# Rescheduling the GpSimd work around the end of the mix product: FFN input sums started earlier, some weight-piece sums moved later

A Trainium2 kernel in Tile, reviewed for correctness before it was run.

## The reference

~~~python
import math
import jax, jax.numpy as jnp
from jax import lax
import numpy as np
D_MODEL = 1024
BATCH = 1
SEQ = 512
DEPTH = 1
D_CONV = 1024
CONV_K = 31
D_RNN = 1280
LRU_HEADS = 16
LRU_BLOCK = D_RNN // LRU_HEADS
LRU_CONV_K = 4
LRU_C = 8.0
D_FF = ((int(math.ceil(8 * D_MODEL / 3)) + 255) // 256) * 256
IN_SPLITS = (2 * D_CONV, D_RNN, D_RNN, D_MODEL, D_MODEL)
D_IN = sum(IN_SPLITS)
EPS = 1e-6
kernel_name = "hybrid_conformer_conv_rglru_gated_block"
def rmsnorm(x, g):
    xf = x.astype(jnp.float32)
    y = xf * lax.rsqrt(jnp.mean(xf * xf, axis=-1, keepdims=True) + EPS)
    return (y * g.astype(jnp.float32)).astype(x.dtype)
def layernorm(x, g, b):
    xf = x.astype(jnp.float32)
    mu = jnp.mean(xf, axis=-1, keepdims=True)
    xc = xf - mu
    var = jnp.mean(xc * xc, axis=-1, keepdims=True)
    y = xc * lax.rsqrt(var + EPS) * g.astype(jnp.float32) + b.astype(jnp.float32)
    return y.astype(x.dtype)
def causal_depthwise_conv(u, w, b):
    k, c = w.shape
    u_pad = jnp.pad(u, ((0, 0), (k - 1, 0), (0, 0)))
    y = lax.conv_general_dilated(
        u_pad, w[:, None, :].astype(u.dtype), window_strides=(1,), padding='VALID',
        dimension_numbers=('NWC', 'WIO', 'NWC'), feature_group_count=c)
    return y + b.astype(u.dtype)
def _linear_recurrence_combine(left, right):
    a1, b1 = left
    a2, b2 = right
    return a1 * a2, a2 * b1 + b2
def rg_lru(xb, wa, ba, wx, bx, lam):
    bsz, s, d = xb.shape
    xf = xb.astype(jnp.float32)
    xh = xf.reshape(bsz, s, LRU_HEADS, LRU_BLOCK)
    r = jax.nn.sigmoid(jnp.einsum('bshi,hij->bshj', xh, wa.astype(jnp.float32)).reshape(bsz, s, d)
                       + ba.astype(jnp.float32))
    i = jax.nn.sigmoid(jnp.einsum('bshi,hij->bshj', xh, wx.astype(jnp.float32)).reshape(bsz, s, d)
                       + bx.astype(jnp.float32))
    log_a = -LRU_C * r * jax.nn.softplus(-lam.astype(jnp.float32))
    a = jnp.exp(log_a)
    mult = jnp.sqrt(-jnp.expm1(2.0 * log_a))
    bterm = mult * (i * xf)
    _, h = lax.associative_scan(_linear_recurrence_combine, (a, bterm), axis=1)
    return h.astype(xb.dtype)
def setup_inputs(seed: int = 0) -> dict:
    key = jax.random.key(seed)
    ks = jax.random.split(key, 32)
    f32 = jnp.float32
    L = DEPTH
    def nrm(k, shape, fan_in, scale=1.0):
        return jax.random.normal(k, shape, f32) * (scale * fan_in ** -0.5)
    def small(k, shape, s=0.02):
        return jax.random.normal(k, shape, f32) * s
    x = jax.random.normal(ks[0], (BATCH, SEQ, D_MODEL), f32)
    a0 = jax.random.uniform(ks[16], (L, D_RNN), f32, 0.9, 0.999)
    lru_lambda = jnp.log(a0) - jnp.log1p(-a0)
    return {
        "x": x,
        "norm1_g": 1.0 + small(ks[1], (L, D_MODEL)),
        "w_in": nrm(ks[2], (L, D_MODEL, D_IN), D_MODEL),
        "b_in": small(ks[3], (L, D_IN)),
        "conv_dw_w": nrm(ks[4], (L, CONV_K, D_CONV), CONV_K),
        "conv_dw_b": small(ks[5], (L, D_CONV)),
        "conv_ln_g": 1.0 + small(ks[6], (L, D_CONV)),
        "conv_ln_b": small(ks[7], (L, D_CONV)),
        "conv_w_out": nrm(ks[8], (L, D_CONV, D_MODEL), D_CONV),
        "conv_b_out": small(ks[9], (L, D_MODEL)),
        "lru_conv_w": nrm(ks[10], (L, LRU_CONV_K, D_RNN), LRU_CONV_K),
        "lru_conv_b": small(ks[11], (L, D_RNN)),
        "lru_wa": nrm(ks[12], (L, LRU_HEADS, LRU_BLOCK, LRU_BLOCK), LRU_BLOCK),
        "lru_ba": small(ks[13], (L, D_RNN)),
        "lru_wx": nrm(ks[14], (L, LRU_HEADS, LRU_BLOCK, LRU_BLOCK), LRU_BLOCK),
        "lru_bx": small(ks[15], (L, D_RNN)),
        "lru_lambda": lru_lambda,
        "lru_w_out": nrm(ks[17], (L, D_RNN, D_MODEL), D_RNN),
        "w_mix_out": nrm(ks[18], (L, D_MODEL, D_MODEL), D_MODEL),
        "norm2_g": 1.0 + small(ks[19], (L, D_MODEL)),
        "ffn_w1": nrm(ks[20], (L, D_MODEL, D_FF), D_MODEL),
        "ffn_w3": nrm(ks[21], (L, D_MODEL, D_FF), D_MODEL),
        "ffn_w2": nrm(ks[22], (L, D_FF, D_MODEL), D_FF),
        "norm_f_g": 1.0 + small(ks[23], (D_MODEL,)),
    }
def reference(x, norm1_g, w_in, b_in, conv_dw_w, conv_dw_b, conv_ln_g, conv_ln_b,
              conv_w_out, conv_b_out, lru_conv_w, lru_conv_b, lru_wa, lru_ba, lru_wx,
              lru_bx, lru_lambda, lru_w_out, w_mix_out, norm2_g, ffn_w1, ffn_w3, ffn_w2,
              norm_f_g):
    split_idx = list(np.cumsum(IN_SPLITS)[:-1])
    for l in range(DEPTH):
        h = rmsnorm(x, norm1_g[l])
        z = h @ w_in[l] + b_in[l]
        z_glu, z_rx, z_rg, z_ga, z_gb = jnp.split(z, split_idx, axis=-1)
        u = z_glu[..., :D_CONV] * jax.nn.sigmoid(z_glu[..., D_CONV:])
        u = causal_depthwise_conv(u, conv_dw_w[l], conv_dw_b[l])
        u = jax.nn.silu(layernorm(u, conv_ln_g[l], conv_ln_b[l]))
        y_a = u @ conv_w_out[l] + conv_b_out[l]
        xb = causal_depthwise_conv(z_rx, lru_conv_w[l], lru_conv_b[l])
        hb = rg_lru(xb, lru_wa[l], lru_ba[l], lru_wx[l], lru_bx[l], lru_lambda[l])
        y_b = (hb * jax.nn.gelu(z_rg, approximate=True)) @ lru_w_out[l]
        m = jax.nn.sigmoid(z_ga) * y_a + jax.nn.sigmoid(z_gb) * y_b
        x = x + m @ w_mix_out[l]
        h = rmsnorm(x, norm2_g[l])
        x = x + (jax.nn.silu(h @ ffn_w1[l]) * (h @ ffn_w3[l])) @ ffn_w2[l]
    return rmsnorm(x, norm_f_g)
_drawn_inputs = setup_inputs
def setup_inputs(seed=0):
    import zlib
    import numpy as np
    out = dict(_drawn_inputs(seed))
    spreads = {}
    factors = {'norm1_g': 5.179,
     'b_in': 2.971,
     'conv_dw_b': 16.362,
     'conv_ln_g': 40.078,
     'conv_ln_b': 42.212,
     'conv_b_out': 30.379,
     'lru_conv_b': 11.073,
     'lru_ba': 41.321,
     'lru_bx': 35.742,
     'norm2_g': 16.303,
     'norm_f_g': 24.489}
    for name, (base, spread) in spreads.items():
        noise = np.random.default_rng([zlib.crc32(name.encode()), seed]).standard_normal(out[name].shape)
        drawn = base * np.exp(spread * noise) if base else spread * noise
        out[name] = __import__('jax').numpy.asarray(drawn.astype(out[name].dtype))
    for name, factor in factors.items():
        out[name] = (out[name] * factor).astype(out[name].dtype)
    return out
~~~

## The kernel before

This version passed the check below.

Parts that the change does not touch are left out, as marked.

~~~python
from contextlib import ExitStack, nullcontext
import concourse.bass as bass
import concourse.tile as tile
from concourse import mybir
from concourse.masks import make_identity
from concourse._compat import with_exitstack
F32 = mybir.dt.float32
F32R = mybir.dt.float32r
AF = mybir.ActivationFunctionType
ALU = mybir.AluOpType
P = 128
T = 512
D = 1024
DC = 1024
DR = 1280
DF = 2816
KC = 31
KL = 4
EPS = 1e-6
LRU_C = 8.0
NH, HB = 16, 80
NT = T // P
ND = D // P
NR = DR // P
NF = DF // P
SLOTS, SHORT = 63, 5
RAW = 4
HL = 5
AHEAD = 4
BEHIND = 5
WARM = 12
FEW, MANY = 32, 112
LAG = 12
PIECES = 3
OUT_PIECES = {1: 4, 2: 2, 3: 2, 4: 2, 5: 2, 6: 2, 7: 2, 8: 2, 9: 2, 10: 1}
SEVEN = (2, 3, 4, 5, 6, 7, 8, 9, 10)
SUMS_AT, SUMS_STEP, SUMS_LAG, STORE_LAG = 4, 3, 2, 5
SUMS_DENSE = 34
F_MIX, OUT_MIX, LATE_LAG = 4, 1, 8
KEPT = {3: 1, 4: 2, 5: 3, 6: 4, 7: 5, 8: 6, 9: 7, 10: 7}
ROWS = [
# ... lines 42 to 65 left out
def tile_block(ctx, tc, a, out):
    nc = tc.nc
    pool = lambda name, bufs, **k: ctx.enter_context(tc.tile_pool(name=name, bufs=bufs, **k))
# ... lines 69 to 74 left out
    def tiles(tag, bufs):
        p_ = pool(tag, bufs)
        return lambda name, dtype=F32: p_.tile([P, T], dtype, tag=tag, name=name)
# ... lines 78 to 80 left out
    def bank(name):
        return psum.tile([P, T], F32, tag="mm", name=name)
    def bank2(name):
        return psum2.tile([P, T], F32, tag="cv", name=name)
    vec, act, pe, pool_e = nc.vector, nc.scalar, nc.tensor, nc.gpsimd
    newest = {}
    def sub(eng, o, x, y):
        return eng.tensor_tensor(out=o, in0=x, in1=y, op=ALU.subtract)
    def split_to(h, l, full, eng, copy=act.copy):
        copy(h, full)
        last = sub(eng, l, full, h.bitcast(F32))
        if eng is pool_e:
            newest["sub"] = last.ins
        return h, l
    def split(name, full, eng, p_=None, copy=act.copy):
        p_ = p_ or pairt(name)
        return split_to(*p_, full, eng, copy)
# ... lines 98 to 100 left out
    loaded_raw = {}
    def wchunk(key, src, kt, cols, where="hl", lo=pool_e, after=None):
        chunks.append((key, src, kt, cols, where, lo, after))
    def load_chunk(i):
        key, src, kt, cols = chunks[i][:4]
        raw = raws.tile([P, 1024], F32, tag="raw", name=f"raw_{key}")
# ... lines 107 to 111 left out
    def emit_chunk():
# ... lines 113 to 119 left out
        if where == "hl":
            hl = hls.tile([P, 2, 1024], F32R, tag="hl", name=f"hl_{key}")
# ... lines 122 to 140 left out
    GLU, RX, RG, GA, GB = 0, 16, 26, 36, 44
# ... lines 142 to 158 left out
    ORDER = """u0 u1 rx0 rx1 gb0 rx2 u2 g0 rx3 gb1 g1 u3 rx4 g2 gb2 r0 r1 u4 g3 rx5 rg0 g4 rx6 rg1 u5 r2 r3 g5 rx7
        gb3 rg2 rx8 g6 rg3 u6 r4 r5 rx9 g7 gb4 rg4 u7 g8 r6 r7 rg5 gb5 g9 rg6 gb6 r8 r9 rg7 gb7 ga0 rg8 ga1 rg9
        ga2 ga3 ga4 ga5 ga6 ga7""".split()
    ORDER = [(t.rstrip("0123456789"), int(t.lstrip("abcdefghijklmnopqrstuvwxyz"))) for t in ORDER]
# ... lines 163 to 177 left out
    dram = ctx.enter_context(tc.tile_pool(name="dram", bufs=1, space=bass.MemoryType.DRAM))
    IN_PLACE = ("t2", "t1", "t4", "t3")
    class Quartered:
        def __init__(self, name, w, kh, lo, parts=(), step=None):
# ... lines 182 to 185 left out
            self.all_sums = [dram.tile([P, 4, T], F32, tag=f"{name}t_{k}", name=f"{name}t_{k}") for k in range(kh)]
            self.sums = {(n, k): self.all_sums[k][:, i, :] for i, n in enumerate(IN_PLACE) if n not in parts for k in range(kh)}
            self.at = {}
            def quarter(n, k):
# ... lines 190 to 192 left out
                return w[:, self.tile(k, i), h * T : (h + 1) * T]
# ... lines 194 to 207 left out
        def order(self):
            return [self.tile(k, i) for k in range(self.kh) for i in range(2)]
# ... lines 210 to 222 left out
        def make_sums(self, k):
            q = [raws.tile([P, 1024], F32, tag="raw", name=f"{self.name}ws{k}_{i}") for i in range(2)]
            for i, v in enumerate(q):
                nc.sync.dma_start(v, self.w[:, self.tile(k, i), :])
# ... lines 227 to 243 left out
    KF = NF // 2
    f_sums = {k: dram.tile([P, 2, 2, 1024], F32, tag=f"fs{k}", name=f"fs{k}") for k in SEVEN}
# ... lines 246 to 268 left out
    def piece_load(name, halves):
        raw = wsums.tile([P, 1024], F32, tag="wsum", name=f"fws{name}")
        for h, src in enumerate(halves):
            nc.sync.dma_start(raw[:, h * T : h * T + T].rearrange("p (e n) -> p e n", e=2), src)
        return raw
    def piece_sums(raw, dest, eng):
        if dest.shape[1] == 2:
            of = raw.rearrange("p (h k e n) -> p h e k n", h=2, k=2, e=2)
# ... lines 277 to 282 left out
        sub(eng, q21, q21, q11)
    def piece_store(raw, dest):
        nc.sync.dma_start(dest, raw.rearrange("p (m n) -> p m n", m=dest.shape[1]))
    def make_f_sums():
# ... lines 287 to 289 left out
        while todo or sums_due or stores_due:
            if stores_due and (emitted[0] >= stores_due[0][0] or not (todo or sums_due)):
                stores_due.pop(0)[1]()
            if sums_due and n >= sums_due[0][0]:
                sums_due.pop(0)[1]()
            if todo and n >= next_at:
                next_at += SUMS_STEP - (n >= SUMS_DENSE)
                name, halves, dest = todo.pop(0)
                with tc.issue_after(newest["load"]):
                    raw = piece_load(name, halves)
                def sums(raw=raw, dest=dest):
                    with tc.issue_after(newest["sub"]):
                        piece_sums(raw, dest, pool_e)
                    def stores():
                        with tc.issue_after(newest["load"]):
                            piece_store(raw, dest)
                    stores_due.append((emitted[0] + STORE_LAG, stores))
                sums_due.append((n + SUMS_LAG, sums))
            n += 1
            yield
# ... lines 310 to 317 left out
    x2_kept = [[dram.tile([P, T], F32, tag=f"x2k{t}{h}", name=f"x2k{t}{h}") for h in range(2)] for t in range(NT)]
    n_rows = sum(n for _, n in ROWS)
    n_first = ROWS[0][1] + ROWS[1][1]
    par = consts.tile([P, n_rows], F32, name="par")
    row_at = lambda c: (0, c) if c < n_first else (1 + (c - n_first) // P, (c - n_first) % P)
    at, col, parts = 0, {}, []
    for name, n in ROWS:
# ... lines 325 to 328 left out
        while done < n:
            m = min(n - done, P - row_at(at + done)[1])
            parts.append((at + done, m, src[done : done + m, :]))
            done += m
        at += n
    rowt = [longt(f"rows{b}") for b in range(row_at(n_rows - 1)[0] + 1)]
    def load_rows(i):
        lo, m, src = parts[i]
        b, r = row_at(lo)
        nc.sync.dma_start(rowt[b][r : r + m, :P], src)
    x_nat = a["x"].rearrange("b (t p) d -> p (b t) d", p=P)
    xt = [[longt(f"x{t}{h}") for h in range(2)] for t in range(NT)]
    def load_x(t):
        for h in range(2):
            nc.sync.dma_start(xt[t][h], x_nat[:, t, h * T : (h + 1) * T])
    eps_t = consts.tile([P, 1], F32, name="eps_t")
    vec.memset(eps_t, EPS)
    warm = consts.tile([P, 1], F32, name="warm")
    act.activation(warm, eps_t, AF.Sqrt)
    ident = consts.tile([P, P], F32, name="ident")
    make_identity(nc, ident)
    ones = consts.tile([P, P], F32, name="ones")
    vec.memset(ones, 1.0)
    onesr = consts.tile([P, P], F32R, name="onesr")
# ... lines 353 to 381 left out
    stats = consts.tile([P, 3 * NT, 3], F32, name="stats")
    n_stats = [0]
    def rstd_begin(half, junk):
# ... lines 385 to 387 left out
        act.activation(junk, half, AF.Square, accum_out=ss[:, 0:1])
        vec.tensor_scalar(out=ss[:, 0:1], in0=ss[:, 0:1], scalar1=1.0 / D, scalar2=EPS, op0=ALU.mult, op1=ALU.add)
        return ss, r
    def rstd_end(begun, half, junk):
# ... lines 392 to 395 left out
        return r
    def rstd_of(halves, junk, between=None):
        begun = rstd_begin(halves[0], junk[0])
        if between:
            between()
        return rstd_end(begun, halves[1], junk[1])
    def turn_half(name, rows, gname, dest, hf, bk, some=range(ND)):
        cs = slice(hf * 256, hf * 256 + 256)
        for c in some:
            ps = bk[c % len(bk)](f"{name}{hf}{c}")
            for t in range(2):
                src = rows[2 * hf + t][c // 4][:, (c % 4) * P : (c % 4 + 1) * P]
                pe.transpose(ps[:, t * P : (t + 1) * P], src, ident)
            g = pc(gname, c)
            h, l = (v[:, cs] for v in dest[c])
            act.activation(h, ps[:, :256], AF.Copy, scale=g)
            last = vec.scalar_tensor_tensor(out=l, in0=ps[:, :256], scalar=g, in1=h.bitcast(F32), op0=ALU.mult, op1=ALU.subtract)
        return last.ins
    def turn_rows(t, ps):
        for c in range(ND):
            at = 256 * (c // 4) + P * (t % 2)
            pe.transpose(ps[c % 4][:, at : at + P], xt[t][c // 4][:, (c % 4) * P : (c % 4 + 1) * P], ident)
    def turned_parts(hf, ps):
        cs = slice(hf * 256, hf * 256 + 256)
        for c in range(ND):
            g, at = pc("norm1_g", c), 256 * (c // 4)
            p_ = ps[c % 4][:, at : at + 256]
            h, l = (v[:, cs] for v in h1p[c])
            act.activation(h, p_, AF.Copy, scale=g)
            vec.scalar_tensor_tensor(out=l, in0=p_, scalar=g, in1=h.bitcast(F32), op0=ALU.mult, op1=ALU.subtract)
    def parts_of(pair_tiles, cs=slice(0, T)):
        return [(h[:, cs], l[:, cs]) for h, l in pair_tiles]
    h1p = [pairt(f"h1{c}") for c in range(ND)]
    def norm1_rows(t, between=lambda: None):
# ... lines 430 to 435 left out
    HALVES = [slice(0, 256), slice(256, 512)]
    EARLY = 2
    EARLY_IN = [(GLU + j + 8 * o) for j in range(EARLY) for o in range(2)]
    early = []
    def early_mm(i, hf):
        m = EARLY_IN[i]
        if hf == 0:
            early.append((m, w_tiles(f"in{m}", ND, 0), bank(f"z{m}")))
        _, ws, ps = early[i]
        if (i, hf) == (0, 0):
            order = [(m, c) for c in range(5) for m in (0, 1)]
            order += [(2, 0), (2, 1), (0, 5), (1, 5), (2, 2), (2, 3), (0, 6), (1, 6), (2, 4), (2, 5), (0, 7), (2, 6), (2, 7), (1, 7)]
# ... lines 448 to 452 left out
            return
        mm3(ps[:, HALVES[hf]], ws, parts_of(h1p, HALVES[hf]), lo_last=hf == 0)
    ET = mybir.EngineType
    with tc.manual_schedule(engines={ET.PE, ET.Activation, ET.DVE, ET.SP}):
        turned = [bank(f"tx0{q}") for q in range(4)]
        norm1_rows(0)
# ... lines 459 to 475 left out
        for i in range(len(parts)):
            if i not in first:
                load_rows(i)
        turn_rows(3, turned)
# ... lines 480 to 488 left out
    sm = consts.tile([P, 6, NR], F32, name="sm")
# ... lines 490 to 493 left out
    act.activation(e, ab, AF.Exp, scale=-1.0)
    vec.tensor_scalar(out=s, in0=e, scalar1=2.0, scalar2=None, op0=ALU.add)
    vec.reciprocal(s, s)
    vec.tensor_tensor(out=s, in0=s, in1=e, op=ALU.mult)
    vec.tensor_tensor(out=s2, in0=s, in1=s, op=ALU.mult)
    n_terms = 9
    vec.tensor_scalar(out=po, in0=s2, scalar1=1.0 / (2 * n_terms - 1), scalar2=1.0 / (2 * n_terms - 3), op0=ALU.mult, op1=ALU.add)
    for k in range(n_terms - 3, -1, -1):
        vec.tensor_tensor(out=po, in0=po, in1=s2, op=ALU.mult)
        vec.tensor_scalar(out=po, in0=po, scalar1=1.0 / (2 * k + 1), scalar2=None, op0=ALU.add)
    vec.tensor_tensor(out=po, in0=po, in1=s, op=ALU.mult)
    vec.scalar_tensor_tensor(out=c4, in0=po, scalar=2.0, in1=c4, op0=ALU.mult, op1=ALU.add)
    c8 = consts.tile([P, NR], F32, name="c8")
    vec.tensor_scalar(out=c8, in0=c4, scalar1=-LRU_C / 2, scalar2=None, op0=ALU.mult)
    vec.tensor_scalar(out=c4, in0=c4, scalar1=-LRU_C / 4, scalar2=None, op0=ALU.mult)
    bh = consts.tile([P, 2, NR], F32, name="bh")
# ... lines 510 to 514 left out
    def in_mm(m):
        if m in ready:
            return ready.pop(m)
        ws = w_tiles(f"in{m}", ND)
        ps = bank(f"z{m}")
# ... lines 520 to 525 left out
    def beside():
        tot = None
        for c0 in range(0, 8, 2):
            while len(u) < c0 + 2:
                yield
            cs = (c0, c0 + 1)
            acc = {}
            for c in cs:
                acc[c] = bank2(f"cv{c}")
                act.activation(acc[c], u[c], AF.Identity, scale=dw(c, 0), bias=pc("conv_dw_b", c))
            for s in range(1, KC):
                for c in cs:
                    vec.scalar_tensor_tensor(out=acc[c][:, s:], in0=u[c][:, : T - s], scalar=dw(c, s), in1=acc[c][:, s:], op0=ALU.mult, op1=ALU.add)
                    yield
            for c in cs:
                act.copy(u[c], acc[c])
                yield
# ... lines 543 to 549 left out
        def pause(n):
            for _ in range(n):
                yield
        tot = longt("lnmt")
        vec.tensor_tensor(out=tot, in0=uc[0], in1=uc[1], op=ALU.add)
        for c in range(2, 8):
            yield
            vec.tensor_tensor(out=tot, in0=tot, in1=uc[c], op=ALU.add)
        tot = split("lnms", tot, vec)
        yield from pause(LAG)
        mean = column_mean("lnm", tot, 1.0 / DC)
        yield
        tot = longt("lnvt")
        for c in range(8):
            sub(vec, uc[c], uc[c], mean)
# ... lines 565 to 567 left out
            if c:
                vec.tensor_tensor(out=tot, in0=tot, in1=q, op=ALU.add)
                yield
        tot = split("lnvs", tot, vec)
# ... lines 572 to 576 left out
        for c in range(8):
            vec.tensor_tensor(out=uc[c], in0=uc[c], in1=rs, op=ALU.mult)
            yield
            act.activation(uc[c], uc[c], AF.Silu, scale=pc("conv_ln_g", c), bias=pc("conv_ln_b", c))
            un.append(split(f"un{c}", uc[c], vec))
            yield
    side = beside()
    behind = [None, None]
    def run_beside(n):
        with tc.issue_after(behind[0]) if behind[0] else nullcontext():
            for _ in range(n):
                next(side, None)
        behind[0] = behind[1] or behind[0]
    def glu(j):
        pv = in_mm(GLU + j)
# ... lines 592 to 594 left out
        act.activation(sg, pg, AF.Sigmoid, bias=b_in(GLU + 8 + j))
        uj = longt(f"u{j}")
        vec.scalar_tensor_tensor(out=uj, in0=pv, scalar=b_in(GLU + j), in1=sg, op0=ALU.add, op1=ALU.mult)
        u.append(uj)
        run_beside(6 if j else 0)
    xb, xbp = [], []
    def rx(j):
        ps = in_mm(RX + j)
        act.activation(ps, ps, AF.Identity, bias=b_in(RX + j))
        o = longt(f"xb{j}")
        lw = lambda s: pc("lru_conv_w", (KL - 1 - s) * NR + j)
        act.activation(o, ps, AF.Identity, scale=lw(0), bias=pc("lru_conv_b", j))
        for s in range(1, KL):
            vec.scalar_tensor_tensor(out=o[:, s:], in0=ps[:, : T - s], scalar=lw(s), in1=o[:, s:], op0=ALU.mult, op1=ALU.add)
        xb.append(o)
        p_ = pairt(f"xb{j}")
        split(f"xb{j}", o, vec, p_)
        xbp.append(p_)
        ext_in(j)
    ext = {}
    def ext_in(i):
        g5, i5 = i - i % 5, i % 5
        for j5 in range(5):
            for at_, nr, tl, r0 in pieces[j5][1]:
                if tl != i5:
                    continue
                key = g5 + j5
                if key not in ext:
                    ext[key] = pairt(f"ext{key}") if j5 % 2 else (longt(f"ext{key}", F32R),)
                src = [v[r0 : r0 + nr, :].bitcast(F32) for v in xbp[i]]
                places = [(0, at_, 0), (1, at_, 1)] if j5 % 2 else [(0, at_ + FEW * k, k % 2) for k in range(3)]
                for d, at0, k in places:
                    nc.sync.dma_start(ext[key][d][at0 : at0 + nr, :].bitcast(F32), src[k])
    hs = xb
    def gates(j):
# ... lines 630 to 632 left out
        for g in range(2):
# ... lines 634 to 640 left out
            else:
                mms.append((oh[: 3 * FEW], ext[j][0][: 3 * FEW]))
            for k, (l, r) in enumerate(mms):
                pe.matmul(ps, l, r, start=k == 0, stop=k == len(mms) - 1)
            banks.append(ps)
        r_, i_ = banks
        th = longt(f"th{j}")
        act.activation(th, r_, AF.Tanh, scale=0.5, bias=bh[:, 0, j : j + 1])
        act.activation(i_, i_, AF.Tanh, scale=0.5, bias=bh[:, 1, j : j + 1])
        A = longt(f"ea{j}")
        act.activation(A, th, AF.Exp, scale=c8[:, j : j + 1], bias=c8[:, j : j + 1])
        act.activation(r_, th, AF.Tanh, scale=c4[:, j : j + 1], bias=c4[:, j : j + 1])
        vec.scalar_tensor_tensor(out=r_, in0=A, scalar=1.0, in1=r_, op0=ALU.add, op1=ALU.mult)
        vec.scalar_tensor_tensor(out=xb[j], in0=i_, scalar=1.0, in1=xb[j], op0=ALU.add, op1=ALU.mult)
        vec.tensor_scalar(out=A, in0=r_, scalar1=1.0, scalar2=None, op0=ALU.add)
        vec.scalar_tensor_tensor(out=th, in0=A, scalar=1.0, in1=r_, op0=ALU.add, op1=ALU.mult)
        rec[j] = A, th
    rec = {}
    def recur(j):
        A, m2 = rec.pop(j)
        mu = bank(f"mu{j}")
        act.activation(mu, m2, AF.Sqrt, scale=-0.25)
        vec.tensor_tensor(out=mu, in0=xb[j], in1=mu, op=ALU.mult)
        vec.tensor_tensor_scan(xb[j], A, mu, 0.0, op0=ALU.mult, op1=ALU.add)
    sgb, sga = [None] * 8, [None] * 8
    def sig(base, j, dest, name):
        ps = in_mm(base + j)
        dest[j] = longt(f"{name}{j}")
        act.activation(dest[j], ps, AF.Sigmoid, bias=b_in(base + j))
    y = []
    def rg(j):
        ps = in_mm(RG + j)
        act.activation(ps, ps, AF.Gelu_apprx_tanh, bias=b_in(RG + j))
        product = vec.tensor_tensor(out=ps, in0=hs[j], in1=ps, op=ALU.mult)
        behind[1] = product.ins if j >= BEHIND else None
        y.append(split(f"y{j}", ps, vec))
    f_todo = [f_piece(k, i, c) for k in SEVEN for i in range(2) for c in (0, 2)]
    out_todo = [o_piece(k, c) for k in range(KF) for c in range(2)]
    f_sums_steps = make_f_sums()
    for kind, j in ORDER:
# ... lines 681 to 709 left out
    run_beside(1000)
    add = lambda o, x, y: vec.tensor_tensor(out=o, in0=x, in1=y, op=ALU.add)
    LO, HI = HALVES
    class Sevenfold:
        def __init__(self, q, lag=0):
            self.lag, self.kept = lag, 0
            self.q, self.uv, self.ops, self.waiting = q, [], [], []
            self.name, self.kh = q.name, q.kh
        def tile(self, j, make):
            k, i = (j % self.kh, j // self.kh) if self.q.step == 1 else divmod(j, 2)
            if i == 0:
                self.uv.append((longt(f"{self.name}u{k}"), longt(f"{self.name}v{k}")))
            for dst, cs in zip(self.uv[k], HALVES):
                make(cs, dst[:, HALVES[i]])
            if i:
                self.waiting.append((k, *self.uv[k]))
                self.release(self.kept)
        def release(self, keep=0):
            while len(self.waiting) > keep:
                self.pair(*self.waiting.pop(0))
        def pair(self, k, ua, va):
            n = self.name
            u_ = split(f"{n}us{k}", ua, vec)
            s1 = shortt(f"{n}s1{k}")[:, LO]
            add(s1, va[:, LO], va[:, HI])
            sp = longt(f"{n}s1p{k}", F32R)
            split_to(sp[:, LO], sp[:, HI], s1, vec)
            e = longt(f"{n}e{k}")
            sub(vec, e[:, HI], ua[:, LO], va[:, LO])
            sub(vec, va[:, LO], s1, ua[:, LO])
            sub(vec, e[:, LO], ua[:, HI], va[:, LO])
            self.ops.append((u_, sp, e, va))
        def product(self, banks, i, x_, w_, start, stop, again=False):
            (xh, xl), (wh, wl) = x_, w_
# ... lines 744 to 746 left out
        def run(self, sums, begun, end):
            n, kh, get = self.name, self.kh, self.q.get
            quarter = lambda p_, cs: tuple(v[:, cs] for v in p_)
            plus = lambda t, h, b_: add(sums[t][h], b_, sums[t][h])
            late = []
            def split_late():
                k = len(late)
                if k < kh:
                    late.append((split(f"{n}eb{k}", self.ops[k][2], vec), split(f"{n}vb{k}", self.ops[k][3], vec)))
            r1, r2 = ([bank(f"{n}{r}{i}") for i in range(2)] for r in ("r1", "r2"))
            r5 = [bank2(f"{n}r5{i}") for i in range(2)]
            for k in range(kh):
                wb21, wb11, wt1 = get(k, "b21", "b11", "t1")
                u_, sp, e, va = self.ops[k]
                todo = [(r1, quarter(u_, LO), wb11), (r2, quarter(u_, HI), wb21), (r5, (sp[:, LO], sp[:, HI]), wt1)]
                ends = k == kh - 1
                order = [(r, i) for i in range(2) for r in (0, 1)] + [(2, 0), (2, 1)] if ends else [(r, i) for r in range(3) for i in range(2)]
                for r, i in order:
                    self.product(todo[r][0], i, *todo[r][1:], k == 0, ends)
                    if ends and r == 1:
                        plus(i, 0, r1[i])
                        plus(i, 0, r2[i])
                if k >= self.lag:
                    split_late()
                begun(k)
            r7, r2 = ([bank(f"{n}{r}{i}") for i in range(2)] for r in ("r7", "r3"))
            def second(k, wb22, wt2, wt3):
                e, va = late[k]
                todo = [(r7, quarter(e, HI), wt3), (r1, quarter(va, LO), wt2), (r2, quarter(e, LO), wb22)]
                ends = k == kh - 1
                order = [(r, i) for i in range(2) for r in (1, 2)] + [(0, 0), (0, 1)] if ends else [(r, i) for r in range(3) for i in range(2)]
                for r, i in order:
                    self.product(todo[r][0], i, *todo[r][1:], r != 1 and k == 0, ends, r == 1)
            def third(i, ks):
                for k in ks:
                    self.product(r1, i, quarter(late[k][1], HI), *get(k, "t4"), False, k == kh - 1, True)
            for k in range(kh - 1):
                second(k, *get(k, "b22", "t2", "t3"))
                split_late()
                if k == 0:
                    for i in range(2):
                        plus(i, 1, r5[i])
                        plus(2 + i, 1, r5[i])
            act.activation(warm, late[-1][1][0][:, :1].bitcast(F32), AF.Sqrt, scale=0.0, bias=eps_t)
            last = get(kh - 1, "b22", "t2", "t3", ahead=AHEAD - 1)
            end(lambda: second(kh - 1, *last), plus, r1, r2, r7, third)
    m7 = Sevenfold(mixq)
    for n, j in enumerate(mixq.order()):
        ws = w_tiles(f"co{j}", ND)
        ps = bank(f"ya{j}")
        mm3(ps, ws, un)
        o = sga[j]
        vec.scalar_tensor_tensor(out=o, in0=ps, scalar=pc("conv_b_out", j), in1=o, op0=ALU.add, op1=ALU.mult)
        m7.tile(j, lambda cs, dst: add(dst, o[:, cs], yb[j][:, cs]))
        if n == 0:
            mixq.make_sums(3)
        next(f_sums_steps, None)
    for _ in f_sums_steps:
        pass
    x2 = [[longt(f"x2{t}{h}") for h in range(2)] for t in range(NT)]
    for t in range(NT):
        for h in range(2):
            nc.sync.dma_start(x2[t][h], x_nat[:, t, h * T : (h + 1) * T])
    h2p = [pairt(f"h2{c}") for c in range(ND)]
    xs = []
    def mix_end(second, plus, r1, r2, r7, third):
        todo = f_todo[-F_MIX:] + [out_todo.pop(0) for _ in range(OUT_MIX)]
        made = []
        def begin(behind=None):
            name, halves, dest = todo.pop(0)
            with tc.issue_after(behind or newest["any"]):
                made.append((piece_load(name, halves), dest))
            piece_sums(*made[-1], pool_e)
        def store(behind=None):
            with tc.issue_after(behind or newest["any"]):
                piece_store(*made.pop(0))
        for _ in range(2):
            begin()
        sc = [[longt(f"xs{t}{h}") for h in range(2)] for t in range(NT)]
        xs.extend(sc)
        begun = [rstd_begin(x2[t][0], sc[t][0]) for t in range(2)]
        def scaled(t, h):
            r = rstd_end(begun[t], x2[t][h], sc[t][h])
            for i in range(2):
                vec.tensor_scalar(out=sc[t][i], in0=x2[t][i], scalar1=r, scalar2=None, op0=ALU.mult)
                newest["kept"] = nc.sync.dma_start(x2_kept[t][i][:, :], x2[t][i]).ins
        with tc.manual_schedule(engines={ET.PE, ET.Activation, ET.DVE}):
            second()
            plus(0, 1, r1[0])
            plus(0, 1, r2[0])
            plus(2, 1, r1[0])
            plus(1, 1, r1[1])
            plus(1, 1, r2[1])
            plus(3, 1, r1[1])
            for t in range(2):
                scaled(t, 1)
            begin(newest["kept"])
            store(newest["kept"])
            for i in range(2):
                third(i, range(2))
            for q in range(2):
                turn_half("th", xs, "norm2_g", h2p, 0, [bank, bank2], range(4 * q, 4 * q + 4))
                for i in range(2):
                    third(i, [2 + q])
            begin()
            store()
            for i in range(2):
                plus(2 + i, 1, r7[i])
                plus(2 + i, 0, r7[i])
            begun.extend(rstd_begin(x2[t][1], sc[t][1]) for t in (2, 3))
            emit_to(emitted[0] + 1)
            begin()
            for i in range(2):
                plus(2 + i, 0, r1[i])
            for t in (2, 3):
                scaled(t, 0)
        while made:
            store()
        assert not todo
    m7.run(x2, lambda k: None, mix_end)
    o7 = Sevenfold(outq, LATE_LAG)
    out_at, out_quota = [None, None], dict(OUT_PIECES)
    def out_step(k):
        if out_at[1]:
            with tc.issue_after(newest["any"]):
                piece_store(*out_at[1])
        if out_at[0]:
            with tc.issue_after(newest["now"]):
                piece_sums(*out_at[0], vec)
        out_at[1], out_at[0] = out_at[0], None
        if out_quota.get(k, 0):
            out_quota[k] -= 1
            name, halves, dest = out_todo.pop(0)
            with tc.issue_after(newest["any"]):
                out_at[0] = piece_load(name, halves), dest
    def ffn_out(j, p1, p3):
        s_ = shortt(f"si{j}")
        act.activation(s_, p1, AF.Silu)
        def make(cs, dst):
            newest["now"] = vec.tensor_tensor(out=dst, in0=s_[:, cs], in1=p3[:, cs], op=ALU.mult).ins
        o7.tile(j, make)
    first_two = [0, 1]
    wf = [(w_tiles(f"f1_{j}", ND, 0), w_tiles(f"f3_{j}", ND, 0)) for j in first_two]
    pf = [(bank(f"f1_{j}"), bank(f"f3_{j}")) for j in first_two]
    for hf in range(2):
        if hf:
            turned = turn_half("th", xs, "norm2_g", h2p, 1, [bank2])
        for i in range(EARLY):
            for w_, p_ in zip(wf[i], pf[i]):
                mm3(p_[:, HALVES[hf]], w_, parts_of(h2p, HALVES[hf]))
    h2 = parts_of(h2p)
    with tc.issue_after(turned):
        emit_to(emitted[0] + 3)
    for i, j in enumerate(first_two):
        ffn_out(j, *pf[i])
    f_in = {n: [] for n in ("a11", "a12", "a22", "s1", "s2", "s3", "s4")}
    def f_inputs():
        for k in range(4):
            a1, a2 = [longt(f"hf{c}") for c in (k, k + 4)]
            for v, c in ((a1, k), (a2, k + 4)):
                pool_e.tensor_tensor(out=v, in0=h2p[c][0].bitcast(F32), in1=h2p[c][1].bitcast(F32), op=ALU.add)
            g = [longt(f"hs{k}_{i}") for i in range(2)]
            s1, s2, s3, s4 = (v[:, cs] for v in g for cs in HALVES)
            add(s1, a1[:, HI], a2[:, HI])
            sub(vec, s2, s1, a1[:, LO])
            sub(vec, s3, a1[:, LO], a1[:, HI])
            sub(vec, s4, a2[:, LO], s2)
            s12, s34 = [split(f"hs{k}_{i}", v, vec) for i, v in enumerate(g)]
            for n, p_, cs in (
                ("a11", h2p[k], LO), ("a12", h2p[k + 4], LO), ("a22", h2p[k + 4], HI),
                ("s1", s12, LO), ("s2", s12, HI), ("s3", s34, LO), ("s4", s34, HI),
            ):
                f_in[n].append(tuple(v[:, cs] for v in p_))
    with tc.issue_after(turned):
        f_inputs()
    WHERE = {
        "b11": ("b11", 0, True), "b21": ("b2", 0, True), "b22": ("b2", 1, False), "t2": ("t0", 0, True),
        "t1": ("t0", 1, False), "t3": ("t1", 1, True), "t4": ("t1", 0, False),
    }
    def ffn_seven(k):
        u_, v_ = longt(f"ou{k}"), longt(f"ov{k}")
        got = {}
        def product(ps, x_, w_, again=False):
            n, e, first = WHERE[w_]
            for i in range(2):
                if n == "b11":
                    if i == 0:
                        got["b11"] = weights(f"fb11_{k}")
                    h, l = (v[:, 4 * i : 4 * i + 4, :] for v in got["b11"])
                else:
                    if first:
                        got[n, i] = weights(f"f{n}{i}_{k}", AHEAD - i)
                    h, l = (v[:, :, e * P : (e + 1) * P] for v in got[n, i])
                for c, (xh, xl) in enumerate(f_in[x_]):
                    for m, (lw, rx_) in enumerate(((h, xh), (h, xl), (l, xh))):
                        pe.matmul(
                            ps[:, HALVES[i]], lw[:, c, :], rx_, start=not (again or i or c or m),
                            stop=bool(i and c == 3 and m == 2), skip_group_check=True,
                        )
                if i == 0 and n != "b11" and not first:
                    emit_to(emitted[0] + 1)
        def out_of(c, dst):
            act.activation(c[:, LO], c[:, LO], AF.Silu)
            newest["now"] = vec.tensor_tensor(out=dst, in0=c[:, LO], in1=c[:, HI], op=ALU.mult).ins
        r1, r2, r3, r5, r7 = bank(f"fr1_{k}"), bank2(f"fr2_{k}"), bank(f"fr3_{k}"), bank2(f"fr5_{k}"), bank(f"fr7_{k}")
        product(r1, "a11", "b11")
        c11 = shortt(f"c11_{k}")
        act.copy(c11, r1)
        product(r2, "a12", "b21")
        add(c11, r2, c11)
        out_of(c11, u_[:, LO])
        out_step(k)
        product(r3, "s4", "b22")
        product(r1, "s2", "t2", True)
        q = shortt(f"q_{k}")
        act.copy(q, r1)
        product(r5, "s1", "t1")
        add(q, r5, q)
        c12 = shortt(f"c12_{k}")
        add(c12, r3, q)
        out_of(c12, u_[:, HI])
        out_step(k)
        o7.release(KEPT.get(k, 0))
        product(r7, "s3", "t3")
        c21 = shortt(f"c21_{k}")
        act.copy(c21, r7)
        add(q, r7, q)
        out_of(q, v_[:, HI])
        product(r1, "a22", "t4", True)
        add(c21, r1, c21)
        out_of(c21, v_[:, LO])
        out_step(k)
        o7.uv.append((u_, v_))
        o7.waiting.append((k, u_, v_))
    for k in range(1, KF):
        if k in SEVEN:
            ffn_seven(k)
            continue
        o7.release(KEPT.get(k, 0))
        o7.kept = KEPT.get(k, 0)
        for j in (2 * k, 2 * k + 1):
            p1, p3 = bank(f"f1_{j}"), bank(f"f3_{j}")
            mm3(p1, w_tiles(f"f1_{j}", ND), h2)
            out_step(k)
            mm3(p3, w_tiles(f"f3_{j}", ND), h2)
            ffn_out(j, p1, p3)
            out_step(k)
    x2 = [[longt(f"x2b{t}{h}") for h in range(2)] for t in range(NT)]
    gf = pairt("gf", F32)
    o_nat = out.rearrange("b (t p) d -> p (b t) d", p=P)
    def loads(k):
        o7.release(max(len(o7.waiting) - 1, 0))
        out_step(("or", k))
        if 2 <= k < 10:
            t, h = divmod(k - 2, 2)
            nc.sync.dma_start(x2[t][h], x2_kept[t][h][:, :])
        elif k == 10:
            assert not out_todo and out_at == [None, None]
            for h in range(2):
                nc.sync.dma_start(gf[h], a["norm_f_g"][h * T : (h + 1) * T].partition_broadcast(P))
    def finish(t, rest=None):
        h = 1 if rest else 0
        o = [shortt(f"of{t}{i}") for i in range(2)]
        def scaled(i):
            vec.tensor_tensor(out=o[i], in0=x2[t][i], in1=gf[i], op=ALU.mult)
        def between():
            scaled(h)
            if rest:
                rest()
            scaled(1 - h)
        r = rstd_of([x2[t][h], x2[t][1 - h]], [bank2(f"jk{t}{i}") for i in range(2)], between)
        vec.tensor_scalar(out=o[1 - h], in0=o[1 - h], scalar1=r, scalar2=None, op0=ALU.mult)
        if t == 2:
            vec.tensor_scalar(out=o[h], in0=o[h], scalar1=r, scalar2=None, op0=ALU.mult)
        else:
            act.activation(o[h], o[h], AF.Copy, scale=r)
        for i in (1 - h, h):
            (nc.scalar if t == 3 and i == h else nc.sync).dma_start(o_nat[:, t, i * T : (i + 1) * T], o[i])
    def out_end(second, plus, r1, r2, r7, third):
        kh, hold = outq.kh, 5
# ... lines 1027 to 1041 left out
        for i in range(2):
# ... lines 1043 to 1045 left out
            finish(2 + i, rest)
    o7.run(x2, loads, out_end)
_INS = [
    "x", "norm1_g", "w_in", "b_in", "conv_dw_w", "conv_dw_b", "conv_ln_g", "conv_ln_b",
# ... lines 1050 to 1053 left out
_OUTS = [((1, T, D), "float32")]
def kernel(**inputs):
# ... lines 1056 to 1062 left out
    for name in _INS:
        arr = _np.ascontiguousarray(inputs[name])
        arrays[f"in_{name}_dram"] = arr
        args[name] = nc.dram_tensor(f"in_{name}_dram", arr.shape, _mybir.dt.from_np(arr.dtype), kind="ExternalInput").ap()
    outs = [
        nc.dram_tensor(f"out_{i}_dram", shape, _mybir.dt.from_np(_np.dtype(dtype)), kind="ExternalOutput").ap()
        for i, (shape, dtype) in enumerate(_OUTS)
    ]
    with _tile.TileContext(nc) as tc:
        tile_block(tc, args, outs[0])
    r = _run(nc, [arrays], core_ids=[0])
    return r.results[0]["out_0_dram"]
~~~

## The change

The change balances the GpSimd work between the end of the mix product and the start of the FFN. As soon as the first 256 columns of `h2p` exist, the full-precision sums of its high and low parts for chunks 0 to 3 are formed into `f_full`. `f_inputs` then adds only the second half of those tiles and one half of chunks 4 to 7. To make room, only three of the five weight pieces in `mix_todo` are processed inside `mix_end`; the other two are loaded, summed and stored around `f_inputs`.

~~~diff
--- before.py
+++ after.py
@@ -808,29 +808,31 @@
         for h in range(2):
             nc.sync.dma_start(x2[t][h], x_nat[:, t, h * T : (h + 1) * T])
     h2p = [pairt(f"h2{c}") for c in range(ND)]
     xs = []
+    mix_todo = f_todo[-F_MIX:] + [out_todo.pop(0) for _ in range(OUT_MIX)]
+    f_full = []
+    def full(dst, c, cs):
+        pool_e.tensor_tensor(out=dst, in0=h2p[c][0][:, cs].bitcast(F32), in1=h2p[c][1][:, cs].bitcast(F32), op=ALU.add)
     def mix_end(second, plus, r1, r2, r7, third):
-        todo = f_todo[-F_MIX:] + [out_todo.pop(0) for _ in range(OUT_MIX)]
         made = []
-        def begin(behind=None):
-            name, halves, dest = todo.pop(0)
-            with tc.issue_after(behind or newest["any"]):
+        def store():
+            with tc.issue_after(newest["any"]):
+                piece_store(*made.pop(0))
+        for n in range(3):
+            name, halves, dest = mix_todo.pop(0)
+            with tc.issue_after(newest["any"]):
                 made.append((piece_load(name, halves), dest))
-            piece_sums(*made[-1], pool_e)
-        def store(behind=None):
-            with tc.issue_after(behind or newest["any"]):
-                piece_store(*made.pop(0))
-        for _ in range(2):
-            begin()
+            if n < 2:
+                piece_sums(*made[-1], pool_e)
         sc = [[longt(f"xs{t}{h}") for h in range(2)] for t in range(NT)]
         xs.extend(sc)
         begun = [rstd_begin(x2[t][0], sc[t][0]) for t in range(2)]
         def scaled(t, h):
             r = rstd_end(begun[t], x2[t][h], sc[t][h])
             for i in range(2):
                 vec.tensor_scalar(out=sc[t][i], in0=x2[t][i], scalar1=r, scalar2=None, op0=ALU.mult)
-                newest["kept"] = nc.sync.dma_start(x2_kept[t][i][:, :], x2[t][i]).ins
+                nc.sync.dma_start(x2_kept[t][i][:, :], x2[t][i])
         with tc.manual_schedule(engines={ET.PE, ET.Activation, ET.DVE}):
             second()
             plus(0, 1, r1[0])
             plus(0, 1, r2[0])
@@ -839,31 +841,29 @@
             plus(1, 1, r2[1])
             plus(3, 1, r1[1])
             for t in range(2):
                 scaled(t, 1)
-            begin(newest["kept"])
-            store(newest["kept"])
             for i in range(2):
                 third(i, range(2))
             for q in range(2):
                 turn_half("th", xs, "norm2_g", h2p, 0, [bank, bank2], range(4 * q, 4 * q + 4))
                 for i in range(2):
                     third(i, [2 + q])
-            begin()
-            store()
+            for k in range(4):
+                f_full.append(longt(f"hf{k}"))
+                full(f_full[k][:, LO], k, LO)
+            piece_sums(*made[2], pool_e)
             for i in range(2):
                 plus(2 + i, 1, r7[i])
                 plus(2 + i, 0, r7[i])
             begun.extend(rstd_begin(x2[t][1], sc[t][1]) for t in (2, 3))
             emit_to(emitted[0] + 1)
-            begin()
             for i in range(2):
                 plus(2 + i, 0, r1[i])
             for t in (2, 3):
                 scaled(t, 0)
         while made:
             store()
-        assert not todo
     m7.run(x2, lambda k: None, mix_end)
     o7 = Sevenfold(outq, LATE_LAG)
     out_at, out_quota = [None, None], dict(OUT_PIECES)
     def out_step(k):
@@ -901,11 +901,11 @@
         ffn_out(j, *pf[i])
     f_in = {n: [] for n in ("a11", "a12", "a22", "s1", "s2", "s3", "s4")}
     def f_inputs():
         for k in range(4):
-            a1, a2 = [longt(f"hf{c}") for c in (k, k + 4)]
-            for v, c in ((a1, k), (a2, k + 4)):
-                pool_e.tensor_tensor(out=v, in0=h2p[c][0].bitcast(F32), in1=h2p[c][1].bitcast(F32), op=ALU.add)
+            a1, a2 = f_full[k], longt(f"hf{k + 4}")
+            full(a1[:, HI], k, HI)
+            full(a2[:, HI], k + 4, HI)
             g = [longt(f"hs{k}_{i}") for i in range(2)]
             s1, s2, s3, s4 = (v[:, cs] for v in g for cs in HALVES)
             add(s1, a1[:, HI], a2[:, HI])
             sub(vec, s2, s1, a1[:, LO])
@@ -916,10 +916,16 @@
                 ("a11", h2p[k], LO), ("a12", h2p[k + 4], LO), ("a22", h2p[k + 4], HI),
                 ("s1", s12, LO), ("s2", s12, HI), ("s3", s34, LO), ("s4", s34, HI),
             ):
                 f_in[n].append(tuple(v[:, cs] for v in p_))
+    made = []
+    with tc.issue_after(newest["any"]):
+        for name, halves, dest in mix_todo:
+            made.append((piece_load(name, halves), dest))
     with tc.issue_after(turned):
         f_inputs()
+        for m in made:
+            piece_sums(*m, pool_e)
     WHERE = {
         "b11": ("b11", 0, True), "b21": ("b2", 0, True), "b22": ("b2", 1, False), "t2": ("t0", 0, True),
         "t1": ("t0", 1, False), "t3": ("t1", 1, True), "t4": ("t1", 0, False),
     }
@@ -977,8 +983,11 @@
         out_of(c21, v_[:, LO])
         out_step(k)
         o7.uv.append((u_, v_))
         o7.waiting.append((k, u_, v_))
+    for m in made:
+        with tc.issue_after(newest["any"]):
+            piece_store(*m)
     for k in range(1, KF):
         if k in SEVEN:
             ffn_seven(k)
             continue
~~~

## The check

The check is the build for the chip, then a run in the instruction-level simulator with its race detector on. The run must end, and the outputs must be finite and agree with the reference within bounds. The ways it can end:

A. it passes
B. a data race: two accesses to the same memory (SBUF, PSUM or DRAM) that nothing orders, a PSUM bank conflict among them
C. a semaphore race: a wait that different increments can meet, or an increment or clear that is not ordered with a wait and can change what the wait sees
D. deadlock or hang: instructions wait on each other for ever, whether the build finds the cycle, the simulator stops, or the run times out
E. NaN or inf turns up in an output or on the way
F. wrong values: finite, but they differ from the reference by more than the check allows
G. a read of memory that was never written or still holds another tile's data, or an access out of bounds
H. the build refuses the kernel: no space, an operand or instruction that the hardware rules do not allow, or a check of the builder such as low-precision accumulation
I. the chip stops the program with an error

## The review, before the run

**Half tiles of `f_full` and `hf4..7` (uninitialised reads).** `full(f_full[k][:, LO], k, LO)` writes columns 0–255 for k = 0..3, after both `turn_half(..., 0, ...)` calls have written those columns of all eight `h2p` pairs. `full(a1[:, HI], k, HI)` follows `turn_half(..., 1, [bank2])`. The readers are `add(s1, a1[:, HI], a2[:, HI])`, `sub(vec, s2, s1, a1[:, LO])`, `sub(vec, s3, a1[:, LO], a1[:, HI])` and `sub(vec, s4, a2[:, LO or HI], s2)`, the last being `sub(vec, s4, a2[:, HI], s2)` if the tuple of the old line is followed. The visible text of the diff hides that one line between hunks, but the unchanged "before" listing has `sub(vec, s4, a2[:, LO], s2)` or `a2[:, HI]` as its deciding operand. The listing reads `sub(vec, s4, a2[:, LO], s2)`, and the algebra confirms it. The table below that line makes `a11` = `h2p[k]` LO, `a12` = `h2p[k + 4]` LO and `a22` = `h2p[k + 4]` HI, so a21 is `h2p[k]` HI. The seven-product scheme needs S1 = a21 + a22, S2 = S1 − a11, S3 = a11 − a21 and S4 = a12 − S2. S4 therefore needs the LO half of `a2`.

After the change, `a2` is a fresh `longt(f"hf{k + 4}")` whose only writer is `full(a2[:, HI], k + 4, HI)`. The early loop in `mix_end` is `for k in range(4)` with `full(f_full[k][:, LO], k, LO)`, so it covers chunks 0–3 only. The old `pool_e.tensor_tensor(out=v, ...)` wrote all 512 columns. Columns 0–255 of `hf4..hf7` now have no writer, yet DVE reads all four.

**What the read meets.** The `long` slots have been reused many times by then (`u`, `xb`, `un`, `xs` and others). The unwritten half thus most likely holds an earlier tile's bytes, which the simulator refuses to read. A never-used slot would hold NaN instead. Both are the same fault, met at the first `s4` subtraction, before any output is produced.

**Slots of the long tag.** At the early sums the live tiles are at most 16 `late`, 8 of the `t4` parts of `mixq`, 8 `x2`, 8 `xs`, 16 `h2p` and 4 `hf`, or 60 in all. If `SLOTS` (63) is the count for this tag, they fit. The `hf` tiles die in `f_inputs`, so the later FFN peak is unchanged.

**Weight pieces.** Three loads precede the manual block, and `piece_sums(*made[2], pool_e)` runs while `made` still has three entries. `while made: store()` empties the list. The remaining two are loaded, summed and stored before the `for k in range(1, KF)` loop. The old code also had three pieces open at once. The pool's depth is not shown, but no store depends on the third piece.

**DRAM order.** `f_todo[-F_MIX:]` is k = 10 of `SEVEN`, and the out piece is the first of `outq`. Both are read well after the moved stores, and the tracked tiles order them.

**Piece count.** `OUT_PIECES` sums to 21; with `OUT_MIX` that is 22 = 2·KF, as before.

**Races.** `full` reads LO columns while `turn_half(..., 1, ...)` writes HI columns, so the regions are disjoint. The remaining accesses are tracked by Tile.

**PSUM.** No bank or matmul flag changes.

**Names.** `made` is local in `mix_end` and separate outside it. Every visible use of `newest["kept"]` is gone.

**Least trust:** `full(a2[:, HI], k + 4, HI)` against `sub(vec, s4, a2[:, LO], s2)`.

Chances: A 5%, B 1%, C 0.5%, D 2%, E 5%, F 2%, G 81%, H 3%, I 0.5%.

Forecast: G

## The result

The version read memory that it had not written, or went out of bounds.

~~~text
RuntimeError: Attempt to read data for sbuf tensor hf4_4774 (id: 553) accessed memory that's potentially conflicting with
  - mxeb1l_4151 (line 77, id: 494)
~~~

## The repair

A later version passed the same check. Against the failing version:

~~~diff
--- before.py
+++ after.py
@@ -806,19 +806,19 @@
     x2 = [[longt(f"x2{t}{h}") for h in range(2)] for t in range(NT)]
     for t in range(NT):
         for h in range(2):
             nc.sync.dma_start(x2[t][h], x_nat[:, t, h * T : (h + 1) * T])
     h2p = [pairt(f"h2{c}") for c in range(ND)]
     xs = []
     mix_todo = f_todo[-F_MIX:] + [out_todo.pop(0) for _ in range(OUT_MIX)]
     f_full = []
     def full(dst, c, cs):
-        pool_e.tensor_tensor(out=dst, in0=h2p[c][0][:, cs].bitcast(F32), in1=h2p[c][1][:, cs].bitcast(F32), op=ALU.add)
+        newest["full"] = pool_e.tensor_tensor(out=dst, in0=h2p[c][0][:, cs].bitcast(F32), in1=h2p[c][1][:, cs].bitcast(F32), op=ALU.add).ins
     def mix_end(second, plus, r1, r2, r7, third):
         made = []
         def store():
             with tc.issue_after(newest["any"]):
                 piece_store(*made.pop(0))
         for n in range(3):
             name, halves, dest = mix_todo.pop(0)
             with tc.issue_after(newest["any"]):
                 made.append((piece_load(name, halves), dest))
@@ -842,22 +842,23 @@
             plus(3, 1, r1[1])
             for t in range(2):
                 scaled(t, 1)
             for i in range(2):
                 third(i, range(2))
             for q in range(2):
                 turn_half("th", xs, "norm2_g", h2p, 0, [bank, bank2], range(4 * q, 4 * q + 4))
                 for i in range(2):
                     third(i, [2 + q])
-            for k in range(4):
-                f_full.append(longt(f"hf{k}"))
-                full(f_full[k][:, LO], k, LO)
-            piece_sums(*made[2], pool_e)
+            for c in range(ND):
+                f_full.append(longt(f"hf{c}"))
+                full(f_full[c][:, LO], c, LO)
+            with tc.issue_after(newest["full"]):
+                piece_sums(*made[2], pool_e)
             for i in range(2):
                 plus(2 + i, 1, r7[i])
                 plus(2 + i, 0, r7[i])
             begun.extend(rstd_begin(x2[t][1], sc[t][1]) for t in (2, 3))
             emit_to(emitted[0] + 1)
             for i in range(2):
                 plus(2 + i, 0, r1[i])
             for t in (2, 3):
                 scaled(t, 0)
@@ -896,19 +897,19 @@
                 mm3(p_[:, HALVES[hf]], w_, parts_of(h2p, HALVES[hf]))
     h2 = parts_of(h2p)
     with tc.issue_after(turned):
         emit_to(emitted[0] + 3)
     for i, j in enumerate(first_two):
         ffn_out(j, *pf[i])
     f_in = {n: [] for n in ("a11", "a12", "a22", "s1", "s2", "s3", "s4")}
     def f_inputs():
         for k in range(4):
-            a1, a2 = f_full[k], longt(f"hf{k + 4}")
+            a1, a2 = f_full[k], f_full[k + 4]
             full(a1[:, HI], k, HI)
             full(a2[:, HI], k + 4, HI)
             g = [longt(f"hs{k}_{i}") for i in range(2)]
             s1, s2, s3, s4 = (v[:, cs] for v in g for cs in HALVES)
             add(s1, a1[:, HI], a2[:, HI])
             sub(vec, s2, s1, a1[:, LO])
             sub(vec, s3, a1[:, LO], a1[:, HI])
             sub(vec, s4, a2[:, LO], s2)
             s12, s34 = [split(f"hs{k}_{i}", v, vec) for i, v in enumerate(g)]
@@ -917,19 +918,20 @@
                 ("s1", s12, LO), ("s2", s12, HI), ("s3", s34, LO), ("s4", s34, HI),
             ):
                 f_in[n].append(tuple(v[:, cs] for v in p_))
     made = []
     with tc.issue_after(newest["any"]):
         for name, halves, dest in mix_todo:
             made.append((piece_load(name, halves), dest))
     with tc.issue_after(turned):
         f_inputs()
-        for m in made:
+    for m in made:
+        with tc.issue_after(newest["full"]):
             piece_sums(*m, pool_e)
     WHERE = {
         "b11": ("b11", 0, True), "b21": ("b2", 0, True), "b22": ("b2", 1, False), "t2": ("t0", 0, True),
         "t1": ("t0", 1, False), "t3": ("t1", 1, True), "t4": ("t1", 0, False),
     }
     def ffn_seven(k):
         u_, v_ = longt(f"ou{k}"), longt(f"ov{k}")
         got = {}
         def product(ps, x_, w_, again=False):
~~~

## Which parts matter

Each of these was run through the same check:

- only the part of the repair at lines 815 to 815 (from `pool_e.tensor_tensor(out=dst, in0=h2p[c][0][:, cs].bitcast(F32), in1=h`) of the failing version: read memory that it had not written, or went out of bounds, as before
- only the part of the repair at lines 905 to 905 (from `a1, a2 = f_full[k], longt(f"hf{k + 4}")`) of the failing version: was refused by the build ("IndexError: list index out of range /   line 1081, in kernel: tile_block(tc, args, outs[0]) /   line 925, in tile_block: f_inputs()")
- the repair without its part at lines 851 to 854 (from `for k in range(4):`) of the failing version: was refused by the build ("IndexError: list index out of range /   line 1082, in kernel: tile_block(tc, args, outs[0]) /   line 925, in tile_block: f_inputs()")
- the repair without its part at lines 905 to 905 (from `a1, a2 = f_full[k], longt(f"hf{k + 4}")`) of the failing version: read memory that it had not written, or went out of bounds, as before
- the repair without its part at lines 926 to 926 (from `for m in made:`) of the failing version: passed the check

## Why

**The fault.** The change replaced one full-width addition into each `hf` tile by half-width ones. For chunks 0 to 3 both halves are covered: `full(f_full[k][:, LO], k, LO)` inside `mix_end` and `full(a1[:, HI], k, HI)` inside `f_inputs`. For chunks 4 to 7 only one half is covered. `a1, a2 = f_full[k], longt(f"hf{k + 4}")` makes a new tile, and its only writer is `full(a2[:, HI], k + 4, HI)`. Columns 0 to 255 of that tile are never written.

`f_inputs` still reads both halves of `a2`. `add(s1, a1[:, HI], a2[:, HI])` takes the written one. `sub(vec, s4, a2[:, LO], s2)`, a line the change did not touch, takes the other. Before the change, `pool_e.tensor_tensor(out=v, ...)` had written all 512 columns.

**How the message arises.** The tool names `hf4`, which is `k + 4` with `k` = 0, the first trip of `f_inputs`.

1. `hf4` gets its slot at its first write, `full(a2[:, HI], k + 4, HI)`. Only the upper half becomes its own data.
2. The slot had earlier held `mxeb1l`, a tile of the mix product's late splits (`split(f"{n}eb{k}", ...)`, `k` = 1). Its bytes remain in columns 0 to 255.
3. The read of `a2[:, LO]` meets those bytes, and the simulator refuses it.

The other three tiles `hf5` to `hf7` have the same hole, but the run stops at the first.

**What cures it.** Two parts of the repair work together.

- The early loop becomes `for c in range(ND)`, so the LO halves of all eight chunks are written.
- `a1, a2 = f_full[k], f_full[k + 4]` makes `f_inputs` use those tiles.

Neither does without the other. Line 905 alone, and the repair without lines 851 to 854, both fail the build with `IndexError: list index out of range`, because `f_full` holds four entries. The repair without line 905 fails as before: the half-written `hf4` to `hf7` made early are left unused, and new tiles of the same names again receive only HI. With both parts every column read has a writer, so this is a cure and not a silenced check.

**What has nothing to do with it.** The reordering of the last `piece_sums` at line 926 is not needed: the repair without it passes. The `newest["full"]` assignment at line 815 alone leaves the fault. In the repair it supplies the key for the `tc.issue_after(newest["full"])` that was added beside the new loop. Both concern the order in which GpSimd work is issued, and no code shown ties them to the unwritten columns.

**What the evidence does not settle.** The two-line repair without any `issue_after` was not run. Neither was the other simple form: keep `longt(f"hf{k + 4}")` and add `full(a2[:, LO], k + 4, LO)` in `f_inputs`.

## On a chip

By the code, it would do harm on a chip too: the `s4` of each of the four chunks would be computed from leftover bytes (for `hf4`, those of `mxeb1l`), then multiplied into `r3` and carried through `c12` into the FFN output, giving wrong numbers. Nothing in the kernel would raise an error there; this rests on the code alone, and no chip run is shown.

## The review in hindsight

The forecast was right, and the place it trusted least is the pair of lines that failed. The deciding step was to match every reader of the `hf` tiles against its writer by half: "The early loop in `mix_end` is `for k in range(4)`", so "Columns 0–255 of `hf4..hf7` now have no writer, yet DVE reads all four." It also predicted that the slot would hold an earlier tile's bytes rather than NaN, which the tool confirmed with `mxeb1l`.

There is one real flaw in how it got there. The first paragraph lists `sub(vec, s4, a2[:, LO or HI], s2)`, then quotes `sub(vec, s4, a2[:, HI], s2)`, a line that appears nowhere, and says the listing has `sub(vec, s4, a2[:, LO], s2)` or `a2[:, HI]` as its deciding operand. The listing prints `sub(vec, s4, a2[:, LO], s2)` plainly, so no doubt was called for. The check through the seven-product algebra, S4 = a12 − S2, is a sound second proof that LO is needed.

## What to carry to other kernels

When a full-width write is split into halves and some of them are moved or dropped, list every later read of the tile by column range, including reads in lines the change leaves alone, and find a writer for each range. Here the unwritten half sat in a reused slot, and the simulator reported the earlier tile's bytes. A loop count such as `range(4)` and the index used later, `k + 4`, have to be checked together: in the runs above, changing either one without the other did not repair the kernel.
